# A change to a kernel

A Trainium2 kernel in raw Bass. Each change is traced through the code before it is run; then its result is given, and at the end why.

## The inputs

From the reference program:

~~~python
D_MODEL = 2048
BATCH = 1
SEQ = 512
DEPTH = 1
GRID_W = 64
ROPE_THETA = 10000.0
RMS_EPS = 1e-6
Q_BLOCK = 128
N_HEADS_A = 8
N_KV_A = 2
HEAD_DIM_A = 128
GROUPS_A = N_HEADS_A // N_KV_A
N_HEADS_B = 8
Q_LORA = 512
KV_LORA = 512
NOPE_DIM_B = 128
ROPE_DIM_B = 64
V_DIM_B = 128
QK_DIM_B = NOPE_DIM_B + ROPE_DIM_B
D_FF = ((8 * D_MODEL // 3 + 255) // 256) * 256
PLE_DIM = 256
COL_SIZES = (
    N_HEADS_A * HEAD_DIM_A,
    N_KV_A * HEAD_DIM_A,
    N_KV_A * HEAD_DIM_A,
    Q_LORA,
    KV_LORA,
    ROPE_DIM_B,
    D_MODEL,
    D_MODEL,
)
IN_COLS = sum(COL_SIZES)
SPLITS = tuple(int(s) for s in np.cumsum(COL_SIZES)[:-1])
kernel_name = "hybrid_gqa_mla_gated_encoder_block"
_drawn_inputs = setup_inputs
def setup_inputs(seed: int = 0) -> dict:
    key = jax.random.key(seed)
    ks = jax.random.split(key, 32)
    f32 = jnp.float32
    def w(k, shape, fan_in):
        return jax.random.normal(k, shape, f32) * (fan_in ** -0.5)
    def gain(k, n):
        return 1.0 + 0.02 * jax.random.normal(k, (DEPTH, n), f32)
    return {
        "x": jax.random.normal(ks[0], (BATCH, SEQ, D_MODEL), f32),
        "p": jax.random.normal(ks[1], (DEPTH, BATCH, SEQ, PLE_DIM), f32),
        "g_mix": gain(ks[2], D_MODEL),
        "w_in": w(ks[3], (DEPTH, D_MODEL, IN_COLS), D_MODEL),
        "q_norm_a": gain(ks[4], HEAD_DIM_A),
        "k_norm_a": gain(ks[5], HEAD_DIM_A),
        "q_a_norm": gain(ks[6], Q_LORA),
        "w_q_b": w(ks[7], (DEPTH, Q_LORA, N_HEADS_B * QK_DIM_B), Q_LORA),
        "kv_a_norm": gain(ks[8], KV_LORA),
        "w_kv_b": w(ks[9], (DEPTH, KV_LORA, N_HEADS_B * (NOPE_DIM_B + V_DIM_B)), KV_LORA),
        "w_a_out": w(ks[10], (DEPTH, N_HEADS_A * HEAD_DIM_A, D_MODEL), N_HEADS_A * HEAD_DIM_A),
        "w_b_out": w(ks[11], (DEPTH, N_HEADS_B * V_DIM_B, D_MODEL), N_HEADS_B * V_DIM_B),
        "w_o": w(ks[12], (DEPTH, D_MODEL, D_MODEL), D_MODEL),
        "g_ffn": gain(ks[13], D_MODEL),
        "w_gate_up": w(ks[14], (DEPTH, D_MODEL, 2 * D_FF), D_MODEL),
        "w_down": w(ks[15], (DEPTH, D_FF, D_MODEL), D_FF),
        "g_ple": gain(ks[16], D_MODEL),
        "w_ple_gate": w(ks[17], (DEPTH, D_MODEL, D_MODEL), D_MODEL),
        "w_ple_proj": w(ks[18], (DEPTH, PLE_DIM, D_MODEL), PLE_DIM),
        "g_ple_post": gain(ks[19], D_MODEL),
        "g_final": 1.0 + 0.02 * jax.random.normal(ks[20], (D_MODEL,), f32),
    }
def setup_inputs(seed=0):
    import zlib
    import numpy as np
    out = dict(_drawn_inputs(seed))
    spreads = {}
    factors = {'g_mix': 8.0,
     'q_norm_a': 8.0,
     'k_norm_a': 8.0,
     'q_a_norm': 8.0,
     'kv_a_norm': 8.0,
     'g_ffn': 4.1,
     'g_ple': 64.0,
     'g_ple_post': 55.248,
     'g_final': 8.263}
    for name, (base, spread) in spreads.items():
        noise = np.random.default_rng([zlib.crc32(name.encode()), seed]).standard_normal(out[name].shape)
        drawn = base * np.exp(spread * noise) if base else spread * noise
        out[name] = __import__('jax').numpy.asarray(drawn.astype(out[name].dtype))
    for name, factor in factors.items():
        out[name] = (out[name] * factor).astype(out[name].dtype)
    return out
~~~

## The kernel

This version passes the check below. Parts that the changes do not touch are left out, as marked.

~~~python
from contextlib import ExitStack
import numpy as np
import concourse.bass as bass
from concourse import mybir
F32 = mybir.dt.float32
F32R = mybir.dt.float32r
ALU = mybir.AluOpType
ACT = mybir.ActivationFunctionType
AX_X = mybir.AxisListType.X
P = 128
SEQ = 512
D = 2048
KD = D // P
HEADS, KV_HEADS, HD = 8, 2, 128
GROUP = HEADS // KV_HEADS
LORA = 512
KL = LORA // P
ROPE_B = 64
QK_B = 128 + ROPE_B
D_FF = 5632
CHUNKS = D_FF // 512
PLE = 256
EPS = 1e-6
GRID_W = 64
THETA = 10000.0
COLS = 256
KP = 4
RAW = 4
HL = 2
C_Q, C_K, C_V = 0, 1024, 1280
C_CQ, C_CKV, C_KR = 1536, 2048, 2560
C_GA, C_GB = 2688, 4736
N_QKV, N_GATE = 0, 28
N_LAT = N_GATE + 8 * 7
N_LAST_GATES = N_LAT + 16
N_FIRST_B = N_LAST_GATES + 6
N_B = N_FIRST_B + 2
N_MERGE = N_B + 16
N_WO = N_MERGE + 32
N_FF = N_WO + 32
N_FF_LOOP = N_FF + 4
N_FF_LAST = N_FF_LOOP + 24 * (CHUNKS - 1)
N_E = N_FF_LAST + 12
N_D = N_E + 4
N_PLE = N_D + 8
N_END = N_PLE + 32
G_GATE = 7
G_LAT = G_GATE + 14
G_FIRST_B = G_LAT + 5
G_B = G_FIRST_B + 1
G_MERGE = G_B + 16
G_WO = G_MERGE + 16
G_FF = G_WO + 8
G_FF_LOOP = G_FF + 1
G_FF_LAST = G_FF_LOOP + 12 * (CHUNKS - 1)
G_E = G_FF_LAST + 3
G_D = G_E + 8
G_PLE = G_D + 8
G_END = G_PLE + 8
G_MIX, G_FFN, G_PLEN, G_POST, G_FIN, G_QA, G_KVA, G_QN, G_KN = 0, 16, 32, 48, 64, 80, 84, 88, 89
GAINS = 90
OP_Q, OP_KR, OP_B = 4, 12, 13
OPS_B = 4
def build(nc, xT, pT, gains, tables, mats, w_in, w_qb, w_kvb, w_a, w_b, w_o, w_gu, w_dn, w_pg, w_pp, outT):
    with ExitStack() as ctx:
        def sb(name, shape, dt=F32):
            return ctx.enter_context(nc.sbuf_tensor(name, shape, dt))
        def sem(name):
            return ctx.enter_context(nc.semaphore(name))
# ... lines 70 to 72 left out
        res = sb("res", [P, KD, SEQ])
        tmp = sb("tmp", [P, 4, SEQ])
# ... lines 75 to 83 left out
        r0 = sb("r0", [P, 8, 2, SEQ], F32R)
        r1 = sb("r1", [P, 8, 2, SEQ], F32R)
        r3 = sb("r3", [P, 8, 2, SEQ], F32R)
        with nc.sbuf_tensor("r2", [P, 8, 2, SEQ], F32R) as r2:
            pass
        emb = sb("emb", [P, KD, SEQ])
        ident, ones = (cm[:, i, :] for i in range(2))
        ps = ctx.enter_context(nc.psum_tensor("ps", [P, 8, SEQ], F32))
        gates = nc.dram_tensor("gates", [2, KD, P, SEQ], F32, kind="Internal").ap()
        raw_in = [sem(f"raw_in{i}") for i in range(RAW)]
        w_hi_done, w_lo_done, piece_used = sem("w_hi_done"), sem("w_lo_done"), sem("piece_used")
        emptied = sem("emptied")
        x_in = [sem(f"x_in{i}") for i in range(4)]
        x_first = sem("x_first")
        x_again = [sem(f"x_again{i}") for i in range(2)]
        gains_in, mats_in, tables_in, p_in = sem("gains_in"), sem("mats_in"), sem("tables_in"), sem("p_in")
        gate_in = [sem(f"gate_in{i}") for i in range(2)]
        gate_out = [sem(f"gate_out{i}") for i in range(2)]
        u_hi, u_lo = sem("u_hi"), sem("u_lo")
        sq_done, acc_done, tot_done = sem("sq_done"), sem("acc_done"), sem("tot_done")
        log_done, root_done, refine, rstd_done = sem("log_done"), sem("root_done"), sem("refine"), sem("rstd_done")
        hsq, htot, hlog, hroot = sem("hsq"), sem("htot"), sem("hlog"), sem("hroot")
# ... lines 106 to 111 left out
        p_turned, pt_hi, pt_lo, pv_done = sem("p_turned"), sem("pt_hi"), sem("pt_lo"), sem("pv_done")
        o_hi, o_lo = sem("o_hi"), sem("o_lo")
        gate_sig = sem("gate_sig")
        mrg_sum, mrg_hi, mrg_lo = sem("mrg_sum"), sem("mrg_hi"), sem("mrg_lo")
# ... lines 116 to 130 left out
        def ff_pair(g):
            return (g - G_FF + 2) % 4
        def n_tile(k):
            return (r3 if k < 8 else r0)[:, k % 8]
        K_A, V_A, Q_A = [r2[:, 0], r2[:, 1]], [r2[:, 2], r2[:, 3]], r2[:, 4]
        PT_A = [r2[:, 5], r2[:, 6], r2[:, 7]]
        Q_B, PE_B, K_B, V_B, KR_B = (r1[:, i] for i in range(5))
        PT_B = [r1[:, 5], r1[:, 6], r1[:, 7]]
        PT_BANK = [4, 5, 7, 4]
        PT_BANK_B = [4, 5, 7, 3]
        PT_BANK_LAST = [4, 5, 7, 0]
        FIRST_K_BANK, FIRST_Q_BANK, FIRST_V_BANK = 2, 4, 6
        LOWER, UPPER = slice(0, ROPE_B), slice(ROPE_B, P)
        P_T = [r1[:, 4], r1[:, 5]]
        PROB = 8
        GATE_IN = [12, 8]
        LAST = N_PLE + 28
        LAST_HI, LAST_LO = r1[:, 0:4], r1[:, 4:8]
        TAIL_PAIR = [2 * ff_pair(G_PLE + 7), 2 * ff_pair(G_PLE + 8)]
        TAIL_SUM = [2 * ff_pair(G_PLE + 9), 2 * ff_pair(G_PLE + 10)]
        HALF = [slice(0, 256), slice(256, 512)]
# ... lines 152 to 155 left out
        def _(sp):
            def load(n, j, w, k0, col, cols=COLS):
                src = w[k0 * P:(k0 + KP) * P, :].rearrange("(k p) c -> p k c", p=P)[:, :, bass.ds(col, cols)]
                if not isinstance(n, int) or n >= RAW:
                    sp.wait_ge(w_lo_done, n - RAW + 1)
                sp.dma_start(raw[:, j, :, 0:cols], src).then_inc(raw_in[j], 16)
# ... lines 162 to 191 left out
            load(N_FIRST_B + 1, 3, w_qb, 0, 0)
            for j in range(2):
                load(N_B + j, j, w_in, 4 * j, C_GB + 7 * COLS)
            load(N_B + 2, 2, w_qb, 0, COLS, cols=P)
            load(N_B + 3, 3, w_kvb, 0, COLS)
            with sp.Fori(1, HEADS // 2) as i:
                for s in range(2):
                    cq, ckv = sp.snap(i * (2 * QK_B) + s * COLS), sp.snap(i * (2 * COLS) + s * COLS)
                    load(i * 4 + N_B + 2 * s, 2 * s, w_qb, 0, cq, cols=P if s else COLS)
                    load(i * 4 + N_B + 2 * s + 1, 2 * s + 1, w_kvb, 0, ckv)
            x_tiles = xT.rearrange("(k p) s -> p k s", p=P)
            with sp.Fori(0, 4) as i:
                for s in range(2):
                    col = sp.snap(i * (2 * COLS) + s * COLS)
                    t = sp.snap(i * 4 + 2 * s)
                    for b, w in enumerate((w_a, w_b)):
                        for j in range(2):
                            load(i * 8 + N_MERGE + 4 * s + 2 * b + j, 2 * b + j, w, 4 * j, col)
                    sp.wait_ge(gate_out[0], 16 * HEADS)
                    sp.wait_ge(gate_out[1], 16 * HEADS)
                    if s == 1:
                        sp.wait_ge(p_turned, 8 * HEADS)
                    sp.wait_ge(emptied, i * 4 + 2 * s + G_MERGE - 2)
                    for b in range(2):
                        sp.dma_start(res[:, GATE_IN[s] + 2 * b:GATE_IN[s] + 2 * b + 2, :],
                                     gates[b].rearrange("k p s -> p k s")[:, bass.ds(t, 2), :]
                                     ).then_inc(gate_in[s], 16)
            sp.wait_ge(op_lo, OP_B + OPS_B * HEADS)
            sp.dma_start(res[:, 0:8, :], x_tiles[:, 0:8, :]).then_inc(x_again[0], 16)
            for j in range(4):
                load(N_WO + j, j, w_o, 4 * j, 0)
            sp.wait_ge(emptied, G_WO)
            sp.dma_start(res[:, 8:16, :], x_tiles[:, 8:16, :]).then_inc(x_again[1], 16)
            with sp.Fori(1, 8) as g:
                col = sp.snap(g * COLS)
                for j in range(4):
                    load(g * 4 + N_WO + j, j, w_o, 4 * j, col)
            def group4(n, w, col):
                for j in range(4):
                    load(n + j, j, w, 4 * j, col)
# ... lines 232 to 264 left out
        def _(pe):
# ... lines 266 to 270 left out
            def piece(n, j, bank, xs, first, last, tiles=2, before=None):
                pe.wait_ge(w_lo_done, n + 1)
                s = j % HL
                for k, x in enumerate(xs):
                    if before:
                        before(k)
                    for t in range(tiles):
                        i = product(ps[:, bank + t, :], w_hi[:, s, k, P * t:P * t + P], w_lo[:, s, k, P * t:P * t + P],
                                    x, first and k == 0, last and k == len(xs) - 1)
                i.then_inc(piece_used, 1)
            def free(g, lag=2):
                if not isinstance(g, int) or g >= lag:
                    pe.wait_ge(emptied, g - lag + 1)
# ... lines 284 to 314 left out
            def turn_p(n, kt, banks):
                if kt == 0:
                    pe.wait_ge(p_done, n * 4 + 4)
                if kt == 3 and banks[3] == banks[0]:
                    pe.wait_ge(pt_lo, n * 4 + 1)
                for q in range(4):
                    i = nc.tensor.transpose(ps[:, banks[kt], q * P:(q + 1) * P],
                                            res[:, PROB + q, kt * P:(kt + 1) * P], ident)
                i.then_inc(p_turned, 1)
            def weigh(n, kt, v, pt):
                pe.wait_ge(pt_lo, n * 4 + kt + 1)
                product(ps[:, 6, :], v[:, 0, kt * P:(kt + 1) * P], v[:, 1, kt * P:(kt + 1) * P], pt[kt % 3],
                        kt == 0, kt == 3).then_inc(pv_done, 1)
# ... lines 328 to 380 left out
            gqa_head(HEADS - 1, 1, False)
            def u_group(n, j0, group, step=None):
                free(group)
                for j in range(4):
                    piece(n + j, j0 + j, 2 * (group % 2), u_pieces(j), j == 0, j == 3)
                    if step and j == 1:
                        step()
            u_group(N_LAT + 8, 0, G_LAT + 2, lambda: total(1, 6))
            u_group(N_LAT + 12, 0, G_LAT + 3)
            u_group(N_LAST_GATES, 0, G_LAT + 4, lambda: total(2, 7))
            def mla_q(h, odd):
                free(h * 2 + G_B)
                piece(h * 2 + N_B, 0, 2, [r2[:, k] for k in range(4)], True, True, tiles=1 if odd else 2)
            def mla_kv(h):
                free(h * 2 + G_B + 1)
                piece(h * 2 + N_B + 1, 1, 0, [r2[:, 4 + k] for k in range(4)], True, True)
            pe.wait_ge(u_lo, 24)
            pe.wait_ge(emptied, G_LAT + 4)
            for j in range(2):
# ... lines 400 to 414 left out
            def mla_head(pair, odd):
# ... lines 416 to 419 left out
                pe.wait_ge(op_lo, h * OPS_B + OP_B + OPS_B)
                mla_kv(h + 1)
                for kt in range(3):
                    turn_p(n, kt, PT_BANK_B)
                pe.wait_ge(emptied, h * 2 + G_B + 3)
                turn_p(n, 3, PT_BANK_B)
                weigh(n, 0, V_B, PT_B)
                weigh(n, 1, V_B, PT_B)
                pe.wait_ge(v_copied, h + 2)
                pe.wait_ge(emptied, h * 2 + G_B + 4)
                turn_v(res[:, 3, :], 0)
                weigh(n, 2, V_B, PT_B)
                weigh(n, 3, V_B, PT_B)
            mla_head(0, 0)
            mla_head(0, 1)
            with pe.Fori(1, HEADS // 2 - 1) as pair:
                mla_head(pair, 0)
                mla_head(pair, 1)
            mla_head(HEADS // 2 - 1, 0)
            def merge_group(pair, b, outputs_ready=None):
                free(pair * 2 + G_MERGE + b)
                r = (r3, r0)[b]
                for j in range(2):
                    if outputs_ready:
                        outputs_ready(j)
                    piece(pair * 4 + N_MERGE + 2 * b + j, j, 2 * (1 - b), [r[:, 4 * j + k] for k in range(4)],
                          j == 0, j == 1)
            mla_score(HEADS - 1, 0)
            pe.wait_ge(o_lo, HEADS)
            merge_group(0, 0)
            pe.wait_ge(op_lo, OP_B + OPS_B * HEADS)
            for kt in range(4):
                turn_p(15, kt, PT_BANK_LAST)
            for kt in range(4):
                weigh(15, kt, V_B, PT_B)
            def outputs_ready(j):
                pe.wait_ge(o_lo, HEADS + 4 * j + 4)
            merge_group(0, 1, outputs_ready)
            merge_group(1, 0)
            merge_group(1, 1)
            merge_group(2, 0)
            with pe.Fori(1, 3) as i:
                for s in range(2):
                    merge_group(i * 2 + s, 1)
                    merge_group(i * 2 + s + 1, 0)
            merge_group(6, 1)
            merge_group(7, 0)
            merge_group(7, 1)
            with pe.Fori(0, 4) as i:
                for s in range(2):
                    free(i * 2 + G_WO + s)
                    for j in range(4):
                        pe.wait_ge(mrg_lo, 2 * j + 2)
                        piece(i * 8 + N_WO + 4 * s + j, j, 2 * (1 - s), [m_tile(4 * j + k) for k in range(4)],
                              j == 0, j == 3)
# ... lines 475 to 556 left out
        def _(act):
            def copy(out, in_, scale=1.0):
                return nc.scalar.activation(out, in_, ACT.Copy, scale=scale)
            def whi(n, j):
                count = (n - j) * 4 + 16
                act.wait_ge(raw_in[j], count)
                if isinstance(n, int) and n >= LAST:
                    act.wait_ge(piece_used, N_D + 8)
                    copy(as_4_by_256(LAST_HI[:, j]), raw[:, j]).then_inc(w_hi_done, 1)
                    return
                if not isinstance(n, int) or n >= HL:
                    act.wait_ge(piece_used, n - HL + 1)
                copy(w_hi[:, j % HL], raw[:, j]).then_inc(w_hi_done, 1)
# ... lines 570 to 593 left out
            def op_split(out, in_, scale=1.0):
                copy(out[:, 0, :], in_, scale).then_inc(op_hi, 1)
            SA, SB = float(HD) ** -0.5, float(QK_B) ** -0.5
# ... lines 597 to 603 left out
            def pt_split(n, kt, pt, banks=PT_BANK):
                act.wait_ge(p_turned, n * 4 + kt + 1)
                if kt == 3:
                    act.wait_ge(pv_done, n * 4 + 1)
                elif kt == 0 and not (isinstance(n, int) and n == 0):
                    act.wait_ge(pv_done, n * 4)
                copy(pt[kt % 3][:, 0, :], ps[:, banks[kt], :]).then_inc(pt_hi, 1)
            def o_split(n, out):
                act.wait_ge(pv_done, n * 4 + 4)
                copy(out, ps[:, 6:7, :]).then_inc(o_hi, 1)
            def ln_exp_table():
                nc.scalar.preload_act_table_set("natural_log_exp_and_others")
# ... lines 616 to 735 left out
            def exps_scaled(n):
                def scaled(q):
                    act.wait_ge(rsum_done, n * 4 + q + 1)
                    copy(res[:, PROB + q, :], res[:, PROB + q, :], rrow[:, q:q + 1]).then_inc(p_done, 1)
                for q in range(4):
                    act.wait_ge(max_done, n * 4 + q + 1)
                    if q == 0:
                        act.wait_ge(p_turned, n * 4)
                    nc.scalar.activation(res[:, PROB + q, :], ps[:, 4 + q, :], ACT.Exp, bias=negmax[:, q:q + 1],
                                         accum_out=psumrow[:, q:q + 1]).then_inc(exp_done, 1)
                    if q:
                        scaled(q - 1)
                scaled(3)
            def mla_q_split(h):
                act.wait_ge(emptied, h * 2 + G_B + 1)
                act.wait_ge(scores, h * 4 + 4 * HEADS)
                op_split(Q_B, res[:, 0, :], SB)
            def mla_pe_split(pair, odd):
                act.wait_ge(roped, pair + 12)
                for rows in (LOWER, UPPER):
                    op_split(PE_B[rows], res[UPPER if odd else LOWER, 6, :], SB)
            def mla_k_split(n, bank=0):
                act.wait_ge(piece_used, n + 1)
                copy(K_B[:, 0, :], ps[:, bank, :]).then_inc(k_hi, 1)
            def mla_v_copy(bank=1):
                copy(res[:, 3, :], ps[:, bank, :]).then_inc(v_copied, 1)
            def mla_v_split(h, bank):
                act.wait_ge(v_turned, h + 3)
                act.wait_ge(pv_done, h * 4 + 4 * HEADS)
                op_split(V_B, ps[:, bank, :])
            whi(N_FIRST_B, 2)
            whi(N_FIRST_B + 1, 3)
            act.wait_ge(roped, 11)
            act.wait_ge(piece_used, N_LAST_GATES + 6)
            op_split(KR_B, res[:, 6, :])
            act.wait_ge(u_lo, 24)
            mla_k_split(N_FIRST_B, FIRST_K_BANK)
            mla_v_copy(FIRST_K_BANK + 1)
            whi(N_B, 0)
            whi(N_B + 1, 1)
            mla_v_split(0, FIRST_V_BANK)
            mla_q_split(0)
            mla_pe_split(0, 0)
            whi(N_B + 2, 2)
            whi(N_B + 3, 3)
            gate_sigmoid(HEADS - 1, 1, G_B + 1)
            ln_exp_table()
            def mla_head(pair, odd):
                h, j0 = pair * 2 + odd, 2 * odd
                n = h + HEADS
                b = h * 2 + N_B + 4
                exps_scaled(n)
                whi(b, j0)
                mla_q_split(h + 1)
                mla_pe_split(pair + odd, not odd)
                mla_k_split(h * 2 + N_B + 3)
                pt_split(n, 0, PT_B, PT_BANK_B)
                pt_split(n, 1, PT_B, PT_BANK_B)
                mla_v_copy()
                pt_split(n, 2, PT_B, PT_BANK_B)
                pt_split(n, 3, PT_B, PT_BANK_B)
                o_split(n, r0[:, bass.ds(h, 1), 0, :])
                mla_v_split(h + 1, 0)
                whi(b + 1, j0 + 1)
            with act.Fori(0, HEADS // 2 - 1) as pair:
                mla_head(pair, 0)
                mla_head(pair, 1)
            mla_head(HEADS // 2 - 1, 0)
            def merge_a(pair):
                whi(pair * 4 + N_MERGE + 2, 2)
                whi(pair * 4 + N_MERGE + 3, 3)
            def merge_b(pair, out):
                whi(pair * 4 + N_MERGE + 4, 0)
                whi(pair * 4 + N_MERGE + 5, 1)
                act.wait_ge(mrg_sum, pair + 1)
                copy(out, tmp[:, 0:2, :]).then_inc(mrg_hi, 1)
            exps_scaled(15)
            whi(N_MERGE + 2, 2)
            whi(N_MERGE + 3, 3)
            for kt in range(4):
                pt_split(15, kt, PT_B, PT_BANK_LAST)
            o_split(15, r0[:, 7:8, 0, :])
            with act.Fori(0, 2) as i:
                for s in range(2):
                    merge_b(i * 2 + s, r1[:, bass.ds(i * 4 + 2 * s, 2), 0, :])
                    merge_a(i * 2 + s + 1)
            for pair in range(4, 8):
                merge_b(pair, r2[:, 2 * pair - 8:2 * pair - 6, 0, :])
                if pair < 7:
                    merge_a(pair + 1)
            ln_exp_table()
            for g in range(8):
                for j in range(4):
                    whi(N_WO + 4 * g + 2 + j, (2 + j) % 4)
                for t in range(2):
                    k = 2 * g + t
                    act.wait_ge(emptied, G_WO + g + 1)
                    copy(n_tile(k)[:, 0, :], res[:, k, :], gn[:, G_FFN + k:G_FFN + k + 1]).then_inc(u_hi, 1)
                    square(24 + k, res[:, k, :], sq_b, emptied, G_WO + g + 1)
            def ff_gate(g):
# ... lines 836 to 932 left out
        def _(dve):
# ... lines 934 to 936 left out
            def wlo(n, j):
                dve.wait_ge(w_hi_done, n + 1)
                if isinstance(n, int) and n >= LAST:
                    dve.wait_ge(piece_used, N_D + 8)
                    tt(as_4_by_256(LAST_LO[:, j]), raw[:, j], as_4_by_256(LAST_HI[:, j]),
                       ALU.subtract).then_inc(w_lo_done, 1)
                    return
                tt(w_lo[:, j % HL], raw[:, j], w_hi[:, j % HL], ALU.subtract).then_inc(w_lo_done, 1)
# ... lines 945 to 949 left out
            def empty(out, bank, r, n):
                dve.wait_ge(piece_used, n + 1)
                tt(out, ps[:, bank:bank + 2, :], both(r), ALU.mult).then_inc(emptied, 1)
# ... lines 953 to 985 left out
            def op_split(idx, out, in_, scale=None):
                dve.wait_ge(op_hi, idx + 1)
                if scale is None:
                    tt(out[:, 1, :], in_, out[:, 0, :], ALU.subtract).then_inc(op_lo, 1)
                else:
                    stt(out[:, 1, :], in_, scale, out[:, 0, :], ALU.mult, ALU.subtract).then_inc(op_lo, 1)
            SA, SB = float(HD) ** -0.5, float(QK_B) ** -0.5
# ... lines 993 to 1006 left out
            def pt_split(n, kt, pt, banks=PT_BANK):
                dve.wait_ge(pt_hi, n * 4 + kt + 1)
                tt(pt[kt % 3][:, 1, :], ps[:, banks[kt], :], pt[kt % 3][:, 0, :], ALU.subtract).then_inc(pt_lo, 1)
            def o_split(n, out):
                dve.wait_ge(o_hi, n + 1)
                tt(out[:, :, 1, :], ps[:, 6:7, :], out[:, :, 0, :], ALU.subtract).then_inc(o_lo, 1)
# ... lines 1013 to 1122 left out
            def mla_q(h, odd):
                dve.wait_ge(op_hi, h * OPS_B + OP_B)
                dve.wait_ge(op_lo, h * OPS_B + OP_B)
                if odd:
                    dve.wait_ge(piece_used, h * 2 + N_B + 1)
                    tt(res[:, 0, :], ps[:, 2, :], rstd[:, 1, :], ALU.mult).then_inc(emptied, 1)
                else:
                    empty(res[:, 0:2, :], 2, 1, h * 2 + N_B)
            def mla_rotate(pair, before):
                rotate(pair + 11, res[:, 1:2, :], 2, res[:, 6:7, :], res[:, 7:8, :], ROPE_B // 2, pair * 4 + 28, before)
            def q_lo(idx):
                op_split(idx, Q_B, res[:, 0, :], SB)
            def pe_lo(idx, odd):
                src = UPPER if odd else LOWER
                dve.wait_ge(op_hi, idx + 2)
# ... lines 1138 to 1157 left out
            wlo(N_B + 3, 3)
            dve.wait_ge(gate_out[1], 16 * (HEADS - 1))
            dve.wait_ge(acc_done, 24)
            empty(tmp[:, 2:4, :], 0, 0, N_B + 1)
            def mla_head(pair, odd):
                h, j0 = pair * 2 + odd, 2 * odd
                n = h + HEADS
                b = h * 2 + N_B + 4
                base = h * OPS_B + OP_B + OPS_B
                softmax(n, False)
                mla_q(h + 1, not odd)
                dve.wait_ge(emptied, h * 2 + G_B + 3)
                if odd:
                    mla_rotate(pair + 1, base)
                wlo(b, j0)
                q_lo(base)
                pe_lo(base + 1, not odd)
                k_lo(h + 1)
                for kt in range(4):
                    pt_split(n, kt, PT_B, PT_BANK_B)
                o_split(n, r0[:, bass.ds(h, 1)])
                op_split(base + 3, V_B, ps[:, 0, :])
                wlo(b + 1, j0 + 1)
            with dve.Fori(0, HEADS // 2 - 1) as pair:
                mla_head(pair, 0)
                mla_head(pair, 1)
            mla_head(HEADS // 2 - 1, 0)
            def gated(out, bank, gate, n):
                dve.wait_ge(piece_used, n + 1)
                tt(out, ps[:, bank:bank + 2, :], gate, ALU.mult).then_inc(emptied, 1)
            def merge_a(pair, s):
                n = pair * 4 + N_MERGE
                wlo(n + 2, 2)
                wlo(n + 3, 3)
                if isinstance(pair, int) and pair == 0:
                    for kt in range(4):
                        pt_split(15, kt, PT_B, PT_BANK_LAST)
                dve.wait_ge(gate_in[s], pair * 16 + 32 - 16 * s)
                dve.wait_ge(w_lo_done, n + 4)
                gated(tmp[:, 0:2, :], 2, res[:, GATE_IN[s]:GATE_IN[s] + 2, :], n + 1)
            def merge_b(pair, s, out):
                n = pair * 4 + N_MERGE
                wlo(n + 4, 0)
                wlo(n + 5, 1)
                gated(tmp[:, 2:4, :], 0, res[:, GATE_IN[s] + 2:GATE_IN[s] + 4, :], n + 3)
                dve.wait_ge(mrg_hi, pair + 1)
                tt(out[:, :, 1, :], tmp[:, 0:2, :], out[:, :, 0, :], ALU.subtract).then_inc(mrg_lo, 1)
            softmax(15, False)
            merge_a(0, 0)
            o_split(15, r0[:, 7:8])
            with dve.Fori(0, 2) as i:
                for s in range(2):
                    merge_b(i * 2 + s, s, r1[:, bass.ds(i * 4 + 2 * s, 2)])
                    merge_a(i * 2 + s + 1, 1 - s)
            for pair in range(4, 8):
                merge_b(pair, pair % 2, r2[:, 2 * pair - 8:2 * pair - 6])
                if pair < 7:
                    merge_a(pair + 1, (pair + 1) % 2)
            def add_residual(d, pair, n):
                dve.wait_ge(piece_used, n + 1)
                r = res[:, 2 * d:2 * d + 2, :]
                tt(r, ps[:, 2 * pair:2 * pair + 2, :], r, ALU.add).then_inc(emptied, 1)
            for g in range(8):
                four(N_WO + 4 * g)
                dve.wait_ge(x_again[g // 4], 16)
                add_residual(g, (G_WO + g) % 2, N_WO + 4 * g + 3)
                dve.wait_ge(emptied, G_WO + g + 1)
                for k in (2 * g, 2 * g + 1):
                    gain_lo(n_tile(k), res[:, k, :], G_FFN + k, 24 + k)
# ... lines 1227 to 1334 left out
        def _(pool):
            def add_square(s, first, norm, sq):
                out = sums(norm)
                pool.wait_ge(sq_done, s + 1)
                if s == first:
                    if norm == 4:
                        pool.wait_ge(u_lo, 42)
                    elif norm:
                        pool.wait_ge(rstd_done, 4 if norm == 5 else norm)
                    nc.gpsimd.tensor_copy(out, sq[:, s % 2, :]).then_inc(acc_done, 1)
                else:
                    pool.wait_ge(acc_done, s)
                    nc.gpsimd.tensor_tensor(out, out, sq[:, s % 2, :], ALU.add).then_inc(acc_done, 1)
            sq_a, sq_b = tmp[:, 2:4, :], tab[:, 0:2, :]
            for norm, first, end in ((0, 0, 16), (1, 16, 20), (2, 20, 24)):
                for s in range(first, end):
                    add_square(s, first, norm, sq_a)
            with pool.Fori(0, 8) as i:
                pool.wait_ge(emptied, i * 2 + G_MERGE + 2)
                nc.gpsimd.tensor_tensor(tmp[:, 0:2, :], tmp[:, 0:2, :], tmp[:, 2:4, :], ALU.add).then_inc(mrg_sum, 1)
            for s in range(24, 40):
                add_square(s, 24, 3, sq_b)
            with pool.Fori(0, CHUNKS) as c:
                for half in range(2):
                    pool.wait_ge(emptied, c * 12 + G_FF + 2 + 2 * half)
                    pool.wait_ge(ff_act, c * 2 + half + 1)
                    nc.gpsimd.tensor_tensor(tmp[:, 2:4, :], tmp[:, 2:4, :], tmp[:, 0:2, :],
                                            ALU.mult).then_inc(ff_mul, 1)
            for norm, first in ((4, 40), (5, 56)):
                for s in range(first, first + 16):
# ... lines 1365 to 1379 left out
INPUTS = ["xT", "pT", "gains", "tables", "mats", "w_in", "w_qb", "w_kvb", "w_a", "w_b", "w_o", "w_gu", "w_dn",
# ... lines 1381 to 1413 left out
def kernel(**inputs):
# ... lines 1415 to 1417 left out
    tiles = ("g_mix", "g_ffn", "g_ple", "g_ple_post", "g_final", "q_a_norm", "kv_a_norm", "q_norm_a", "k_norm_a")
# ... lines 1419 to 1431 left out
    args = [nc.dram_tensor(k, given[k].shape, F32, kind="ExternalInput").ap() for k in INPUTS]
    out = nc.dram_tensor("outT", (D, SEQ), F32, kind="ExternalOutput").ap()
# ... lines 1434 to 1437 left out
~~~

## The check

Each version is built for the chip and then run in the instruction-level simulator with its race detector on. The run must end, and the outputs must be finite and agree with the reference within bounds. A version can fail by a data race, a semaphore race, a deadlock, NaN or inf, wrong values, a read of memory that it has not written, or a refusal by the build. The simulator fills memory that was never written with NaN and refuses most reads of bytes that still belong to an earlier tile.

## Change 1, to the kernel above

~~~diff
--- before.py
+++ after.py
@@ -35,8 +35,8 @@
 N_LAST_GATES = N_LAT + 16
 N_FIRST_B = N_LAST_GATES + 6
 N_B = N_FIRST_B + 2
-N_MERGE = N_B + 16
-N_WO = N_MERGE + 32
+N_MERGE = N_B + 32
+N_WO = N_MERGE + 16
 N_FF = N_WO + 32
 N_FF_LOOP = N_FF + 4
 N_FF_LAST = N_FF_LOOP + 24 * (CHUNKS - 1)
@@ -48,8 +48,8 @@
 G_LAT = G_GATE + 14
 G_FIRST_B = G_LAT + 5
 G_B = G_FIRST_B + 1
-G_MERGE = G_B + 16
-G_WO = G_MERGE + 16
+G_MERGE = G_B + 24
+G_WO = G_MERGE + 8
 G_FF = G_WO + 8
 G_FF_LOOP = G_FF + 1
 G_FF_LAST = G_FF_LOOP + 12 * (CHUNKS - 1)
@@ -90,6 +90,7 @@
         ident, ones = (cm[:, i, :] for i in range(2))
         ps = ctx.enter_context(nc.psum_tensor("ps", [P, 8, SEQ], F32))
         gates = nc.dram_tensor("gates", [2, KD, P, SEQ], F32, kind="Internal").ap()
+        gated_a = nc.dram_tensor("gated_a", [KD, P, SEQ], F32, kind="Internal").ap()
         raw_in = [sem(f"raw_in{i}") for i in range(RAW)]
         w_hi_done, w_lo_done, piece_used = sem("w_hi_done"), sem("w_lo_done"), sem("piece_used")
         emptied = sem("emptied")
@@ -99,6 +100,8 @@
         gains_in, mats_in, tables_in, p_in = sem("gains_in"), sem("mats_in"), sem("tables_in"), sem("p_in")
         gate_in = [sem(f"gate_in{i}") for i in range(2)]
         gate_out = [sem(f"gate_out{i}") for i in range(2)]
+        gate_a_in = [sem(f"gate_a_in{i}") for i in range(2)]
+        gated_a_out = [sem(f"gated_a_out{i}") for i in range(2)]
         u_hi, u_lo = sem("u_hi"), sem("u_lo")
         sq_done, acc_done, tot_done = sem("sq_done"), sem("acc_done"), sem("tot_done")
         log_done, root_done, refine, rstd_done = sem("log_done"), sem("root_done"), sem("refine"), sem("rstd_done")
@@ -137,13 +140,12 @@
         Q_B, PE_B, K_B, V_B, KR_B = (r1[:, i] for i in range(5))
         PT_B = [r1[:, 5], r1[:, 6], r1[:, 7]]
         PT_BANK = [4, 5, 7, 4]
-        PT_BANK_B = [4, 5, 7, 3]
-        PT_BANK_LAST = [4, 5, 7, 0]
         FIRST_K_BANK, FIRST_Q_BANK, FIRST_V_BANK = 2, 4, 6
         LOWER, UPPER = slice(0, ROPE_B), slice(ROPE_B, P)
         P_T = [r1[:, 4], r1[:, 5]]
         PROB = 8
         GATE_IN = [12, 8]
+        GATE_A = [12, 14]
         LAST = N_PLE + 28
         LAST_HI, LAST_LO = r1[:, 0:4], r1[:, 4:8]
         TAIL_PAIR = [2 * ff_pair(G_PLE + 7), 2 * ff_pair(G_PLE + 8)]
@@ -192,35 +194,71 @@
             load(N_FIRST_B + 1, 3, w_qb, 0, 0)
             for j in range(2):
                 load(N_B + j, j, w_in, 4 * j, C_GB + 7 * COLS)
+            def gate_a(i, s):
+                sp.dma_start(res[:, GATE_A[s]:GATE_A[s] + 2, :],
+                             gates[0].rearrange("k p s -> p k s")[:, bass.ds(i * 2, 2), :]).then_inc(gate_a_in[s], 16)
+            def gated_a_store(i, s):
+                sp.wait_ge(emptied, i * 3 + G_B + 5)
+                sp.dma_start(gated_a.rearrange("k p s -> p k s")[:, bass.ds(i * 2, 2), :],
+                             tmp[:, 2 * s:2 * s + 2, :]).then_inc(gated_a_out[s], 16)
+            def head_loads(pair, odd):
+                n = pair * 8 + odd * 4 + N_B - 2
+                cq, ckv = sp.snap(pair * (2 * QK_B) + odd * COLS), sp.snap(pair * (2 * COLS) + odd * COLS)
+                load(n, 2, w_qb, 0, cq, cols=P if odd else COLS)
+                load(n + 1, 3, w_kvb, 0, ckv)
+                ca = sp.snap(pair * (2 * COLS) + (odd - 1) * COLS)
+                for j in range(2):
+                    load(n + 2 + j, j, w_a, 4 * j, ca)
             load(N_B + 2, 2, w_qb, 0, COLS, cols=P)
             load(N_B + 3, 3, w_kvb, 0, COLS)
-            with sp.Fori(1, HEADS // 2) as i:
-                for s in range(2):
-                    cq, ckv = sp.snap(i * (2 * QK_B) + s * COLS), sp.snap(i * (2 * COLS) + s * COLS)
-                    load(i * 4 + N_B + 2 * s, 2 * s, w_qb, 0, cq, cols=P if s else COLS)
-                    load(i * 4 + N_B + 2 * s + 1, 2 * s + 1, w_kvb, 0, ckv)
+            for j in range(2):
+                load(N_B + 4 + j, j, w_a, 4 * j, 0)
+            sp.wait_ge(gate_out[0], 16 * HEADS)
+            gate_a(0, 0)
+            with sp.Fori(1, 2) as pair:
+                head_loads(pair, 0)
+                gate_a(pair * 2 - 1, 1)
+                head_loads(pair, 1)
+                gated_a_store(pair * 2 - 2, 0)
+                gate_a(pair * 2, 0)
+            with sp.Fori(2, HEADS // 2) as pair:
+                for odd in range(2):
+                    head_loads(pair, odd)
+                    gated_a_store(pair * 2 + odd - 3, 1 - odd)
+                    gate_a(pair * 2 + odd - 1, 1 - odd)
+            for j in range(2):
+                load(N_B + 30 + j, 2 + j, w_a, 4 * j, 7 * COLS)
+            gated_a_store(5, 1)
+            gate_a(7, 1)
+            for j in range(2):
+                load(N_MERGE + j, j, w_b, 0, j * COLS)
+            gated_a_store(6, 0)
+            for j in range(2):
+                load(N_MERGE + 2 + j, 2 + j, w_b, 4, j * COLS)
+            gated_a_store(7, 1)
             x_tiles = xT.rearrange("(k p) s -> p k s", p=P)
-            with sp.Fori(0, 4) as i:
+            def merge_in(p, s):
+                for b, src in enumerate((gated_a, gates[1])):
+                    sp.dma_start(res[:, GATE_IN[s] + 2 * b:GATE_IN[s] + 2 * b + 2, :],
+                                 src.rearrange("k p s -> p k s")[:, bass.ds(p * 2, 2), :]).then_inc(gate_in[s], 16)
+            sp.wait_ge(gate_out[1], 16 * HEADS)
+            sp.wait_ge(gated_a_out[0], 16 * HEADS // 2)
+            merge_in(0, 0)
+            sp.wait_ge(p_turned, 8 * HEADS)
+            sp.wait_ge(gated_a_out[1], 16 * HEADS // 2)
+            merge_in(1, 1)
+            with sp.Fori(1, 4) as i:
                 for s in range(2):
                     col = sp.snap(i * (2 * COLS) + s * COLS)
-                    t = sp.snap(i * 4 + 2 * s)
-                    for b, w in enumerate((w_a, w_b)):
-                        for j in range(2):
-                            load(i * 8 + N_MERGE + 4 * s + 2 * b + j, 2 * b + j, w, 4 * j, col)
-                    sp.wait_ge(gate_out[0], 16 * HEADS)
-                    sp.wait_ge(gate_out[1], 16 * HEADS)
-                    if s == 1:
-                        sp.wait_ge(p_turned, 8 * HEADS)
-                    sp.wait_ge(emptied, i * 4 + 2 * s + G_MERGE - 2)
-                    for b in range(2):
-                        sp.dma_start(res[:, GATE_IN[s] + 2 * b:GATE_IN[s] + 2 * b + 2, :],
-                                     gates[b].rearrange("k p s -> p k s")[:, bass.ds(t, 2), :]
-                                     ).then_inc(gate_in[s], 16)
+                    for j in range(2):
+                        load(i * 4 + N_MERGE + 2 * s + j, 2 * s + j, w_b, 4 * j, col)
+                    sp.wait_ge(mrg_sum, i * 2 + s - 1)
+                    merge_in(i * 2 + s, s)
             sp.wait_ge(op_lo, OP_B + OPS_B * HEADS)
             sp.dma_start(res[:, 0:8, :], x_tiles[:, 0:8, :]).then_inc(x_again[0], 16)
             for j in range(4):
                 load(N_WO + j, j, w_o, 4 * j, 0)
-            sp.wait_ge(emptied, G_WO)
+            sp.wait_ge(mrg_sum, 8)
             sp.dma_start(res[:, 8:16, :], x_tiles[:, 8:16, :]).then_inc(x_again[1], 16)
             with sp.Fori(1, 8) as g:
                 col = sp.snap(g * COLS)
@@ -389,11 +427,14 @@
             u_group(N_LAT + 12, 0, G_LAT + 3)
             u_group(N_LAST_GATES, 0, G_LAT + 4, lambda: total(2, 7))
             def mla_q(h, odd):
-                free(h * 2 + G_B)
-                piece(h * 2 + N_B, 0, 2, [r2[:, k] for k in range(4)], True, True, tiles=1 if odd else 2)
+                pe.wait_ge(emptied, h * 3 + G_B - 1)
+                piece(h * 4 + N_B - 2, 2, 2, [r2[:, k] for k in range(4)], True, True, tiles=1 if odd else 2)
             def mla_kv(h):
-                free(h * 2 + G_B + 1)
-                piece(h * 2 + N_B + 1, 1, 0, [r2[:, 4 + k] for k in range(4)], True, True)
+                piece(h * 4 + N_B - 1, 3, 0, [r2[:, 4 + k] for k in range(4)], True, True)
+            def a_rows(j):
+                return [r3[:, 4 * j + k] for k in range(4)]
+            def b_rows(j):
+                return [r0[:, 4 * j + k] for k in range(4)]
             pe.wait_ge(u_lo, 24)
             pe.wait_ge(emptied, G_LAT + 4)
             for j in range(2):
@@ -420,51 +461,51 @@
                 pe.wait_ge(op_lo, h * OPS_B + OP_B + OPS_B)
                 mla_kv(h + 1)
                 for kt in range(3):
-                    turn_p(n, kt, PT_BANK_B)
-                pe.wait_ge(emptied, h * 2 + G_B + 3)
-                turn_p(n, 3, PT_BANK_B)
+                    turn_p(n, kt, PT_BANK)
+                pe.wait_ge(emptied, h * 3 + G_B + 3)
+                piece(h * 4 + N_B + 4, 0, 2, a_rows(0), True, False)
                 weigh(n, 0, V_B, PT_B)
+                turn_p(n, 3, PT_BANK)
                 weigh(n, 1, V_B, PT_B)
                 pe.wait_ge(v_copied, h + 2)
-                pe.wait_ge(emptied, h * 2 + G_B + 4)
+                pe.wait_ge(emptied, h * 3 + G_B + 4)
                 turn_v(res[:, 3, :], 0)
                 weigh(n, 2, V_B, PT_B)
-                weigh(n, 3, V_B, PT_B)
+                def last_weigh(k):
+                    if k == 2:
+                        weigh(n, 3, V_B, PT_B)
+                piece(h * 4 + N_B + 5, 1, 2, a_rows(1), False, True, before=last_weigh)
             mla_head(0, 0)
             mla_head(0, 1)
             with pe.Fori(1, HEADS // 2 - 1) as pair:
                 mla_head(pair, 0)
                 mla_head(pair, 1)
             mla_head(HEADS // 2 - 1, 0)
-            def merge_group(pair, b, outputs_ready=None):
-                free(pair * 2 + G_MERGE + b)
-                r = (r3, r0)[b]
-                for j in range(2):
-                    if outputs_ready:
-                        outputs_ready(j)
-                    piece(pair * 4 + N_MERGE + 2 * b + j, j, 2 * (1 - b), [r[:, 4 * j + k] for k in range(4)],
-                          j == 0, j == 1)
             mla_score(HEADS - 1, 0)
-            pe.wait_ge(o_lo, HEADS)
-            merge_group(0, 0)
             pe.wait_ge(op_lo, OP_B + OPS_B * HEADS)
-            for kt in range(4):
-                turn_p(15, kt, PT_BANK_LAST)
-            for kt in range(4):
-                weigh(15, kt, V_B, PT_B)
-            def outputs_ready(j):
-                pe.wait_ge(o_lo, HEADS + 4 * j + 4)
-            merge_group(0, 1, outputs_ready)
-            merge_group(1, 0)
-            merge_group(1, 1)
-            merge_group(2, 0)
-            with pe.Fori(1, 3) as i:
+            for j in range(2):
+                piece(N_B + 30 + j, 2 + j, 0, a_rows(j), j == 0, j == 1)
+            for kt in range(3):
+                turn_p(15, kt, PT_BANK)
+            pe.wait_ge(emptied, G_B + 23)
+            piece(N_MERGE, 0, 2, b_rows(0), True, False)
+            weigh(15, 0, V_B, PT_B)
+            turn_p(15, 3, PT_BANK)
+            weigh(15, 1, V_B, PT_B)
+            weigh(15, 2, V_B, PT_B)
+            pe.wait_ge(emptied, G_MERGE)
+            def last_weigh(k):
+                if k == 2:
+                    weigh(15, 3, V_B, PT_B)
+            piece(N_MERGE + 1, 1, 0, b_rows(0), True, False, before=last_weigh)
+            pe.wait_ge(o_lo, 2 * HEADS)
+            for p in range(2):
+                piece(N_MERGE + 2 + p, 2 + p, 2 * (1 - p), b_rows(1), False, True)
+            with pe.Fori(1, 4) as i:
                 for s in range(2):
-                    merge_group(i * 2 + s, 1)
-                    merge_group(i * 2 + s + 1, 0)
-            merge_group(6, 1)
-            merge_group(7, 0)
-            merge_group(7, 1)
+                    free(i * 2 + G_MERGE + s)
+                    for j in range(2):
+                        piece(i * 4 + N_MERGE + 2 * s + j, 2 * s + j, 2 * (1 - s), b_rows(j), j == 0, j == 1)
             with pe.Fori(0, 4) as i:
                 for s in range(2):
                     free(i * 2 + G_WO + s)
@@ -746,8 +787,8 @@
                     if q:
                         scaled(q - 1)
                 scaled(3)
-            def mla_q_split(h):
-                act.wait_ge(emptied, h * 2 + G_B + 1)
+            def mla_q_split(h, need):
+                act.wait_ge(emptied, need)
                 act.wait_ge(scores, h * 4 + 4 * HEADS)
                 op_split(Q_B, res[:, 0, :], SB)
             def mla_pe_split(pair, odd):
@@ -774,55 +815,50 @@
             whi(N_B, 0)
             whi(N_B + 1, 1)
             mla_v_split(0, FIRST_V_BANK)
-            mla_q_split(0)
+            mla_q_split(0, G_B + 1)
             mla_pe_split(0, 0)
             whi(N_B + 2, 2)
             whi(N_B + 3, 3)
             gate_sigmoid(HEADS - 1, 1, G_B + 1)
             ln_exp_table()
             def mla_head(pair, odd):
-                h, j0 = pair * 2 + odd, 2 * odd
+                h = pair * 2 + odd
                 n = h + HEADS
-                b = h * 2 + N_B + 4
+                b = h * 4 + N_B + 4
                 exps_scaled(n)
-                whi(b, j0)
-                mla_q_split(h + 1)
+                whi(b, 0)
+                mla_q_split(h + 1, h * 3 + G_B + 3)
                 mla_pe_split(pair + odd, not odd)
-                mla_k_split(h * 2 + N_B + 3)
-                pt_split(n, 0, PT_B, PT_BANK_B)
-                pt_split(n, 1, PT_B, PT_BANK_B)
+                mla_k_split(b - 1)
                 mla_v_copy()
-                pt_split(n, 2, PT_B, PT_BANK_B)
-                pt_split(n, 3, PT_B, PT_BANK_B)
+                whi(b + 1, 1)
+                for kt in range(3):
+                    pt_split(n, kt, PT_B)
+                whi(b + 2, 2)
+                pt_split(n, 3, PT_B)
                 o_split(n, r0[:, bass.ds(h, 1), 0, :])
                 mla_v_split(h + 1, 0)
-                whi(b + 1, j0 + 1)
+                whi(b + 3, 3)
             with act.Fori(0, HEADS // 2 - 1) as pair:
                 mla_head(pair, 0)
                 mla_head(pair, 1)
             mla_head(HEADS // 2 - 1, 0)
-            def merge_a(pair):
-                whi(pair * 4 + N_MERGE + 2, 2)
-                whi(pair * 4 + N_MERGE + 3, 3)
-            def merge_b(pair, out):
-                whi(pair * 4 + N_MERGE + 4, 0)
-                whi(pair * 4 + N_MERGE + 5, 1)
-                act.wait_ge(mrg_sum, pair + 1)
-                copy(out, tmp[:, 0:2, :]).then_inc(mrg_hi, 1)
             exps_scaled(15)
+            whi(N_MERGE, 0)
+            for kt in range(3):
+                pt_split(15, kt, PT_B)
+            whi(N_MERGE + 1, 1)
+            pt_split(15, 3, PT_B)
             whi(N_MERGE + 2, 2)
+            o_split(15, r0[:, 7:8, 0, :])
             whi(N_MERGE + 3, 3)
-            for kt in range(4):
-                pt_split(15, kt, PT_B, PT_BANK_LAST)
-            o_split(15, r0[:, 7:8, 0, :])
-            with act.Fori(0, 2) as i:
-                for s in range(2):
-                    merge_b(i * 2 + s, r1[:, bass.ds(i * 4 + 2 * s, 2), 0, :])
-                    merge_a(i * 2 + s + 1)
-            for pair in range(4, 8):
-                merge_b(pair, r2[:, 2 * pair - 8:2 * pair - 6, 0, :])
-                if pair < 7:
-                    merge_a(pair + 1)
+            for p in range(8):
+                if p != 1:
+                    whi(N_MERGE + 4 if p == 0 else N_MERGE + 2 * p + 2, (2 * p + 2) % 4 if p else 0)
+                if p:
+                    whi(N_MERGE + 5 if p == 1 else N_MERGE + 2 * p + 3, (2 * p + 3) % 4)
+                act.wait_ge(mrg_sum, p + 1)
+                copy((r1 if p < 4 else r2)[:, 2 * p % 8:2 * p % 8 + 2, 0, :], tmp[:, 0:2, :]).then_inc(mrg_hi, 1)
             ln_exp_table()
             for g in range(8):
                 for j in range(4):
@@ -1124,10 +1160,10 @@
                 dve.wait_ge(op_hi, h * OPS_B + OP_B)
                 dve.wait_ge(op_lo, h * OPS_B + OP_B)
                 if odd:
-                    dve.wait_ge(piece_used, h * 2 + N_B + 1)
+                    dve.wait_ge(piece_used, h * 4 + N_B - 1)
                     tt(res[:, 0, :], ps[:, 2, :], rstd[:, 1, :], ALU.mult).then_inc(emptied, 1)
                 else:
-                    empty(res[:, 0:2, :], 2, 1, h * 2 + N_B)
+                    empty(res[:, 0:2, :], 2, 1, h * 4 + N_B - 2)
             def mla_rotate(pair, before):
                 rotate(pair + 11, res[:, 1:2, :], 2, res[:, 6:7, :], res[:, 7:8, :], ROPE_B // 2, pair * 4 + 28, before)
             def q_lo(idx):
@@ -1159,60 +1195,75 @@
             dve.wait_ge(gate_out[1], 16 * (HEADS - 1))
             dve.wait_ge(acc_done, 24)
             empty(tmp[:, 2:4, :], 0, 0, N_B + 1)
+            def gated(out, bank, gate, n):
+                dve.wait_ge(piece_used, n + 1)
+                tt(out, ps[:, bank:bank + 2, :], gate, ALU.mult).then_inc(emptied, 1)
+            def gated_a_group(pair, s, bank, n):
+                dve.wait_ge(gate_a_in[s], pair * 16 + 16)
+                if isinstance(pair, int) and pair == 0:
+                    dve.wait_ge(gate_out[s], 16 * HEADS)
+                else:
+                    dve.wait_ge(gated_a_out[s], pair * 16)
+                gated(tmp[:, 2 * s:2 * s + 2, :], bank, res[:, GATE_A[s]:GATE_A[s] + 2, :], n)
             def mla_head(pair, odd):
-                h, j0 = pair * 2 + odd, 2 * odd
+                h = pair * 2 + odd
                 n = h + HEADS
-                b = h * 2 + N_B + 4
+                b = h * 4 + N_B + 4
                 base = h * OPS_B + OP_B + OPS_B
                 softmax(n, False)
                 mla_q(h + 1, not odd)
-                dve.wait_ge(emptied, h * 2 + G_B + 3)
+                wlo(b, 0)
+                dve.wait_ge(emptied, h * 3 + G_B + 3)
                 if odd:
                     mla_rotate(pair + 1, base)
-                wlo(b, j0)
                 q_lo(base)
                 pe_lo(base + 1, not odd)
                 k_lo(h + 1)
-                for kt in range(4):
-                    pt_split(n, kt, PT_B, PT_BANK_B)
+                wlo(b + 1, 1)
+                for kt in range(3):
+                    pt_split(n, kt, PT_B)
+                wlo(b + 2, 2)
+                pt_split(n, 3, PT_B)
                 o_split(n, r0[:, bass.ds(h, 1)])
                 op_split(base + 3, V_B, ps[:, 0, :])
-                wlo(b + 1, j0 + 1)
-            with dve.Fori(0, HEADS // 2 - 1) as pair:
+                gated_a_group(pair, odd, 2, b + 1)
+                wlo(b + 3, 3)
+            mla_head(0, 0)
+            mla_head(0, 1)
+            with dve.Fori(1, HEADS // 2 - 1) as pair:
                 mla_head(pair, 0)
                 mla_head(pair, 1)
             mla_head(HEADS // 2 - 1, 0)
-            def gated(out, bank, gate, n):
-                dve.wait_ge(piece_used, n + 1)
-                tt(out, ps[:, bank:bank + 2, :], gate, ALU.mult).then_inc(emptied, 1)
-            def merge_a(pair, s):
-                n = pair * 4 + N_MERGE
-                wlo(n + 2, 2)
-                wlo(n + 3, 3)
-                if isinstance(pair, int) and pair == 0:
-                    for kt in range(4):
-                        pt_split(15, kt, PT_B, PT_BANK_LAST)
-                dve.wait_ge(gate_in[s], pair * 16 + 32 - 16 * s)
-                dve.wait_ge(w_lo_done, n + 4)
-                gated(tmp[:, 0:2, :], 2, res[:, GATE_IN[s]:GATE_IN[s] + 2, :], n + 1)
-            def merge_b(pair, s, out):
-                n = pair * 4 + N_MERGE
-                wlo(n + 4, 0)
-                wlo(n + 5, 1)
-                gated(tmp[:, 2:4, :], 0, res[:, GATE_IN[s] + 2:GATE_IN[s] + 4, :], n + 3)
-                dve.wait_ge(mrg_hi, pair + 1)
+            softmax(15, False)
+            wlo(N_MERGE, 0)
+            for kt in range(3):
+                pt_split(15, kt, PT_B)
+            gated_a_group(3, 1, 0, N_MERGE - 1)
+            wlo(N_MERGE + 1, 1)
+            pt_split(15, 3, PT_B)
+            wlo(N_MERGE + 2, 2)
+            o_split(15, r0[:, 7:8])
+            wlo(N_MERGE + 3, 3)
+            def merge_lo(p):
+                out = (r1 if p < 4 else r2)[:, 2 * p % 8:2 * p % 8 + 2]
+                dve.wait_ge(mrg_hi, p + 1)
                 tt(out[:, :, 1, :], tmp[:, 0:2, :], out[:, :, 0, :], ALU.subtract).then_inc(mrg_lo, 1)
-            softmax(15, False)
-            merge_a(0, 0)
-            o_split(15, r0[:, 7:8])
-            with dve.Fori(0, 2) as i:
-                for s in range(2):
-                    merge_b(i * 2 + s, s, r1[:, bass.ds(i * 4 + 2 * s, 2)])
-                    merge_a(i * 2 + s + 1, 1 - s)
-            for pair in range(4, 8):
-                merge_b(pair, pair % 2, r2[:, 2 * pair - 8:2 * pair - 6])
-                if pair < 7:
-                    merge_a(pair + 1, (pair + 1) % 2)
+            for p in range(8):
+                s = p % 2
+                if p > 1:
+                    wlo(N_MERGE + 2 * p + 2, (2 * p + 2) % 4)
+                if p:
+                    wlo(N_MERGE + (5 if p == 1 else 2 * p + 3), 1 if p == 1 else (2 * p + 3) % 4)
+                dve.wait_ge(gate_in[s], 32 * (p // 2) + 32)
+                if p:
+                    dve.wait_ge(mrg_sum, p)
+                else:
+                    dve.wait_ge(gated_a_out[1], 16 * HEADS // 2)
+                gated(tmp[:, 2:4, :], 2 * (1 - s), res[:, GATE_IN[s] + 2:GATE_IN[s] + 4, :],
+                      N_MERGE + (2 + p if p < 2 else 2 * p + 1))
+                if p == 0:
+                    wlo(N_MERGE + 4, 0)
+                merge_lo(p)
             def add_residual(d, pair, n):
                 dve.wait_ge(piece_used, n + 1)
                 r = res[:, 2 * d:2 * d + 2, :]
@@ -1349,9 +1400,14 @@
             for norm, first, end in ((0, 0, 16), (1, 16, 20), (2, 20, 24)):
                 for s in range(first, end):
                     add_square(s, first, norm, sq_a)
-            with pool.Fori(0, 8) as i:
-                pool.wait_ge(emptied, i * 2 + G_MERGE + 2)
-                nc.gpsimd.tensor_tensor(tmp[:, 0:2, :], tmp[:, 0:2, :], tmp[:, 2:4, :], ALU.add).then_inc(mrg_sum, 1)
+            for p in range(8):
+                pool.wait_ge(emptied, G_MERGE + p + 1)
+                if p:
+                    pool.wait_ge(mrg_lo, p)
+                else:
+                    pool.wait_ge(gated_a_out[0], 16 * HEADS // 2)
+                nc.gpsimd.tensor_tensor(tmp[:, 0:2, :], tmp[:, 2:4, :],
+                                        res[:, GATE_IN[p % 2]:GATE_IN[p % 2] + 2, :], ALU.add).then_inc(mrg_sum, 1)
             for s in range(24, 40):
                 add_square(s, 24, 3, sq_b)
             with pool.Fori(0, CHUNKS) as c:
~~~

### Trace

1. Diff by hunk.
   - Constants: N_MERGE = N_B+32, N_WO = N_MERGE+16; G_MERGE = G_B+24, G_WO = G_MERGE+8.
   - New DRAM `gated_a`; new semaphores `gate_a_in[2]`, `gated_a_out[2]`.
   - `PT_BANK_B` and `PT_BANK_LAST` go; `GATE_A = [12, 14]` (res tiles) arrives.
   - SP: MLA weight loads interleaved with w_a; `gate_a` loads into res 12–15; `gated_a_store` from tmp; `merge_in`; x reload waits on `mrg_sum`.
   - PE: each MLA head adds two w_a pieces into banks 2/3; a tail group 7 in banks 0/1; merge is w_b only.
   - ACT and DVE: piece numbers, `gated_a_group`, new merge loops.
   - Pool: adds tmp 2:4 to the `gated_a` tiles in res into tmp 0:2.

2. Piece numbers. N_LAT = 84, N_LAST_GATES = 100, N_FIRST_B = 106, N_B = 108. PE takes `mla_q(h+1)` = h*4+N_B+2, `mla_kv(h+1)` = +3, then +4 and +5.
   - Head 0: 110, 111, 112, 113. Head 3: 122 to 125. Head 6: 134 to 137.
   - Then N_B+30, 31 = 138, 139, then N_MERGE = 140.
   - `whi` needs (n-j) divisible by 4: 110-2, 112-0, 138-2 and 140-0 all are. Piece slots `j % HL` alternate 0, 1 in that order, so the numbering is consistent.

3. Load columns. `head_loads(1, 0)` has n = 114, cq = 384 and ckv = 512 (head 2), and w_a column (0-1)*256+512 = 256, group 1, consumed by head 1's pieces 116, 117. `head_loads(3, 1)` ends with w_a column 1536, group 6, as pieces 136, 137; group 7 is 138, 139. w_b pieces 140 to 143 are row half 0 for columns 0 and 256, then row half 4 for the same two. PE puts 140 and 142 in bank 2, and 141 and 143 in bank 0. These match.

4. Does bank 4, now holding kt = 3, collide? `turn_p` has `if kt == 3 and banks[3] == banks[0]: pe.wait_ge(pt_lo, n * 4 + 1)`, so DVE's read of the first transpose is done. `weigh(n, 3)` waits `pt_lo` n*4+4 before later PE work, so the next scores come after the last read. PT slot 0 is protected by ACT's `act.wait_ge(pv_done, n * 4 + 1)`.

5. Could ACT and PE wait on each other inside a head? With b = h*4+N_B+4, `whi(b, 0)` needs piece b-2 (q), `whi(b+1)` needs b-1 (kv), `whi(b+2)` needs piece b. PE runs piece b after turns 0–2 and `emptied` h*3+G_B+3, which DVE posts from `mla_q`. `whi(b+2)` comes before ACT's last `pt_split`, while PE's piece b does not need that split. `last_weigh` inside piece b+1 needs `pt_lo` n*4+4, which follows `turn_p(n, 3)`, issued earlier. No cycle shows here.

6. Count `emptied`. In the passing code DVE waits `emptied, h * 2 + G_B + 3` just after `mla_q(h + 1)`, so G_B+2 is the count before head 0; PE's bank 0 wait of h*2+G_B+4 names the second increment. `k_lo` is partly left out, so that increment is inferred from these waits. Seven heads gave G_B+16 = old G_MERGE, which the old Pool wait `i * 2 + G_MERGE + 2` confirms.
   - New: each head posts h*3+G_B+3, +4 and, from `gated_a_group`, +5. Head 0 ends at G_B+5, head 3 at G_B+14, head 6 at G_B+23.
   - After head 6 there is no further `mla_q` or `k_lo`. `gated_a_group(3, 1, 0, N_MERGE - 1)` alone posts the next one: G_B+24.
   - That equals the new G_MERGE, and PE agrees: `pe.wait_ge(emptied, G_B + 23)` before bank 2, `pe.wait_ge(emptied, G_MERGE)` before bank 0.

7. The stores. `gated_a_store(i, s)` opens with `sp.wait_ge(emptied, i * 3 + G_B + 5)`.
   - i = 0: G_B+5, met by head 0. i = 3: G_B+14, met. i = 6: G_B+23, met by head 6.
   - i = 7: 21 + 5, so G_B+26, which is G_MERGE+2. Group 7 itself posts only G_B+24. The formula assumes three increments in a stage that has one.

8. Can anything else raise `emptied` by two before that store? After group 7, DVE runs `wlo`, `pt_split(15, 3)`, `wlo`, `o_split` and `wlo`, none of which touches `emptied`. The next increment is `gated` in the merge loop at p = 0. In front of it stand `dve.wait_ge(gate_in[s], 32 * (p // 2) + 32)`, that is `gate_in[0]` at 32, and `dve.wait_ge(gated_a_out[1], 16 * HEADS // 2)`, that is 64.
   - `gate_in[0]` is raised by `merge_in(0, 0)`, which SP issues after `gated_a_store(7, 1)` in its own stream.
   - `gated_a_out[1]` at 64 needs four stores: groups 1, 3, 5 and 7. The fourth is the blocked one.
   So SP waits for two merge increments from DVE, and DVE waits for SP's store and loads. The cycle is closed.

9. Could an omitted increment lift the count? If `emptied` ran two higher at this point, DVE's self-wait G_B+3 in head 0 and Pool's exact `G_MERGE + p + 1` would no longer mark the operation they follow, nor would `G_WO + g + 1` after `add_residual`. The constants agree with step 6 everywhere else, so the count stands at G_B+24.

10. Remaining places.
   - Stores and reloads of slot s alternate; `gate_a(2, 0)` follows store 0's wait G_B+5, so res 12:14 has been read.
   - `gated_a_group` at pair 1 asks `gate_a_in[0]` for 32 and `gated_a_out[0]` for 16, both issued ahead of it; the DMA full-count rule in the Trainium skill's "DMA: Bandwidth & Descriptors" is kept, with each later wait at a whole multiple of 16.
   - The load waits do not block earlier: load 121 in `head_loads(2, 0)` (n = 122 to 125) and its followers need only `wlo` steps that precede the gated step they serve.
   - Pool's operands are tmp and res, all SBUF, so no PSUM operand reaches it.
   - `merge_in(1, 1)` into res 8–11 waits `p_turned` 64, after the last transpose, but it is never reached.

11. Weighing. The heads up to 6 and group 7's multiplication should run. SP then should stop at `gated_a_store(7, 1)` on `emptied` ≥ G_B+26 with the count at G_B+24, while DVE stops at merge p = 0. This holds on every schedule, and no earlier fault was found. The forecast is a deadlock.

Verdict before the run: it deadlocks (chance of passing: 3 in 100).

### Result

The version deadlocked.

~~~text
DeadlockException: Deadlock detected!
simulate(): machine quiescent with 5 timeline(s) still parked — deadlock:
  Core 0: DVE waits for SP, SP waits for DVE.
  The program has branches, so an instruction said to be still to come may never run.
  Core 0: DVE is stuck at I-10108 (EventSemaphore, just before kernel.py:1200): gate_in0 (Sem119) is 0 and must be >= 32. SP I-411 (DMACopy, kernel.py:242) would add 16, but comes 2 instructions after I-408, where SP is stuck; 3 more instructions would add to it.
  Core 0: SP is stuck at I-408 (DMACopy, kernel.py:202): emptied (Sem107) is 51 and must be >= 53. DVE I-10109 (TensorTensor, kernel.py:1200) would add 1, but comes 1 instruction after I-10108, where DVE is stuck; 66 more instructions would add to it.
  Core 0: PL is stuck at I-10955 (EventSemaphore, just before kernel.py:1409): emptied (Sem107) is 51 and must be >= 52. DVE I-10109 (TensorTensor, kernel.py:1200) would add 1, but comes 1 instruction after I-10108, where DVE is stuck; 66 more instructions would add to it.
  Core 0: PE is stuck at I-11328 (FusedRegOps, just before kernel.py:306): emptied (Sem107) is 51 and must be >= 52. DVE I-10109 (TensorTensor, kernel.py:1200) would add 1, but comes 1 instruction after I-10108, where DVE is stuck; 66 more instructions would add to it.
  Core 0: ACT is stuck at I-7994 (EventSemaphore, just before kernel.py:600): raw_in0 (Sem100) is 576 and must be >= 592. SP I-431 (DMACopy, kernel.py:163) would add 16, but comes 11 instructions after I-408, where SP is stuck; 16 more instructions would add to it.
~~~

## Trying a fix

Steps 7 and 8 found this fault. The message's SP line at `emptied` 51, needing 53, is G_B+24 against G_B+26, with G_B = 27; DVE's `gate_in0` at 0, needing 32, is the other half. The last store has to wait for G_MERGE.

~~~diff
--- before.py
+++ after.py
@@ -199,5 +199,6 @@
                              gates[0].rearrange("k p s -> p k s")[:, bass.ds(i * 2, 2), :]).then_inc(gate_a_in[s], 16)
             def gated_a_store(i, s):
-                sp.wait_ge(emptied, i * 3 + G_B + 5)
+                last = isinstance(i, int) and i == HEADS - 1
+                sp.wait_ge(emptied, G_MERGE if last else i * 3 + G_B + 5)
                 sp.dma_start(gated_a.rearrange("k p s -> p k s")[:, bass.ds(i * 2, 2), :],
                              tmp[:, 2 * s:2 * s + 2, :]).then_inc(gated_a_out[s], 16)
~~~

G_MERGE is 51, the count that group 7's multiplication posts after writing `tmp[:, 2:4, :]`, so the store runs on finished data and the merge loads can follow. Stores 0 to 6 keep their waits. The new risk is the merge stage, which has not run to its end yet: its waits on `mrg_sum`, `mrg_lo` and `gate_in`, and its piece numbers up to N_WO, recount consistently. Left-out lines after it rest on G_WO and N_WO, both unchanged in value. Chance of passing: 88 in 100.

The patched version passed the check.

The run confirms the forecast: with the last store waiting for G_MERGE the check passes, and the merge stage that the deadlock had cut short brings no second fault; the patched version was not run on a chip. The patch cures the fault. The store still follows the multiplication that fills `tmp[:, 2:4, :]`, stores 0 to 6 keep their waits, and no part of the change or overlap is given up. The code shows no other place to mend.

## Why change 1 failed

The rule, from the code and the message: a wait cannot be met by increments that stand behind the waiter, whether in its own stream or in a stream that waits for it. Before the change there were no stores of gated groups, and SP's merge loads waited `emptied, i * 4 + 2 * s + G_MERGE - 2`, a count that earlier groups had posted.

A chip would hang too; the Trainium skill's "Debugging Trainium Hangs" lists unsatisfiable semaphore waits as a cause.

The trace in hindsight. The forecast was right. Steps 6 to 8 decided it. The message settles step 9's doubt and the inference in step 6, which concerned the increment of `k_lo`; step 6 calls `k_lo` partly left out, but none of its body is printed.

Step 10 is false in "load 121 in `head_loads(2, 0)`": that call has n = 122, so its loads are 122 to 125; load 121 is the last of `head_loads(1, 1)`, n = 118. This did not affect the finding. The trace named no second fault, and the run of the patched version showed none.

To carry over. When a wait formula written for a repeated stage is reused for a shortened last stage, recount the increments of that last stage and check that those still missing do not come from work that depends on the waiter.
